# A change to a kernel

A Trainium2 kernel in raw Bass. Each change is traced through the code before it is run; then its result is given, and at the end why.

## The inputs

From the reference program:

~~~python
D_MODEL = 2048
BATCH = 1
SEQ = 512
DEPTH = 2
DEC_BATCH = 1
DEC_SEQ = 64
PAST_LEN = 512
CHUNK = 64
Q_BLOCK = 128
N_A_LAYERS = DEPTH // 2
N_B_LAYERS = DEPTH - N_A_LAYERS
FOX_HEADS = 16
FOX_HEAD_DIM = D_MODEL // FOX_HEADS
FOX_WIDTH = FOX_HEADS * FOX_HEAD_DIM
FOX_IN = 4 * FOX_WIDTH + FOX_HEADS
FOX_FORGET_BIAS = 3.0
MLA_HEADS = 16
Q_LORA_RANK = 512
KV_LORA_RANK = 512
QK_NOPE_DIM = 128
QK_ROPE_DIM = 64
V_HEAD_DIM = 128
MLA_WIDTH = MLA_HEADS * V_HEAD_DIM
MLA_IN = Q_LORA_RANK + MLA_WIDTH
MLA_SCALE = (QK_NOPE_DIM + QK_ROPE_DIM) ** -0.5
FOX_SCALE = FOX_HEAD_DIM ** -0.5
ROPE_THETA = 10000.0
NORM_EPS = 1e-6
NEG_INF = -1e30
kernel_name = 'yoco_fox_mla_streaming_encoder'
~~~

The reference program's inputs, by name, type and shape:

~~~text
x_prompt: float32 [1, 512, 2048]
x_sample: float32 [1, 64, 2048]
cache_fox_k: float32 [1, 1, 512, 16, 128]
cache_fox_v: float32 [1, 1, 512, 16, 128]
cache_fox_logf: float32 [1, 1, 512, 16]
cache_mla_ckv: float32 [1, 512, 512]
cache_mla_krope: float32 [1, 512, 64]
fox_norm_g: float32 [1, 2048]
fox_w_in: float32 [1, 2048, 8208]
fox_b_f: float32 [1, 16]
fox_q_norm_g: float32 [1, 128]
fox_k_norm_g: float32 [1, 128]
fox_w_out: float32 [1, 2048, 2048]
kv_norm_g: float32 [2048]
mla_w_dkv: float32 [2048, 576]
mla_ckv_norm_g: float32 [512]
mla_krope_norm_g: float32 [64]
mla_w_ukv: float32 [512, 16, 256]
mla_knope_norm_g: float32 [128]
mla_norm_g: float32 [1, 2048]
mla_w_in: float32 [1, 2048, 2560]
mla_qa_norm_g: float32 [1, 512]
mla_w_uq: float32 [1, 512, 16, 192]
mla_qnope_norm_g: float32 [1, 128]
mla_qrope_norm_g: float32 [1, 64]
mla_w_out: float32 [1, 2048, 2048]
~~~

## The kernel

This version passes the check below. Parts that the changes do not touch are left out, as marked.

~~~python
from collections import namedtuple
from contextlib import ExitStack
import numpy as np
import concourse.bass as bass
from concourse import mybir
F32 = mybir.dt.float32
F32R = mybir.dt.float32r
BF16 = mybir.dt.bfloat16
ALU = mybir.AluOpType
ACT = mybir.ActivationFunctionType
AX = mybir.AxisListType
P = 128
D_MODEL, SEQ, NEW, PAST = 2048, 512, 64, 512
HEADS, HD = 16, 128
LAT, ROPE = 512, 64
# ... lines 16 to 23 left out
TT = NT + 1
SM = NT
KT = D_MODEL // P
LT = LAT // P
UK = 2
RAW_FOX = 2
TIME = SEQ + PAST + NEW
SAMP = PAST + NEW
BR = HD + ROPE
class Sig:
    def __init__(self, sem, per=1, unit=1, credit=0, ahead=0):
        self.sem, self.per, self.unit, self.credit, self.ahead = sem, per, unit, credit, ahead
# ... lines 36 to 52 left out
class Core:
# ... lines 54 to 58 left out
        self.Y = self.X + 73728
        self.W = self.Y + 40960
        self.bank = [ctx.enter_context(nc.psum_tensor(f"bank{b}", [P, 512], F32)) for b in range(8)]
        self.used = []
    def at(self, name, shape, dt, offset):
        size = int(np.prod(shape[1:])) * (2 if dt == BF16 else 4)
        assert offset + size <= self.limit, (name, offset + size, self.limit)
        return self.nc.alloc_sbuf_tensor_at(name, list(shape), dt, offset=offset)
    def packer(self, offset):
        cur = [offset]
        def place(name, shape, dt=F32):
            t = self.at(name, shape, dt, cur[0])
            cur[0] += (int(np.prod(shape[1:])) * (2 if dt == BF16 else 4) + 63) // 64 * 64
            return t
        place.cur = cur
        return place
    def sem(self, name, per=1, unit=1, credit=0, ahead=0):
# ... lines 76 to 87 left out
class Gemm:
    def __init__(self, c, tag, src, steps_, units, kk, n, raw, act, gain, place, slots=2, wplace=None):
        self.slots = slots
        self.c, self.src, self.steps, self.units, self.kk, self.n, self.raws = c, src, steps_, units, kk, n, raw
        self.hi, self.lo, self.smp = act
        self.gain = gain
        assert units % raw == 0 or raw >= units * steps_
        self.raw = [place(f"{tag}_raw{i}", [P, kk, n]) for i in range(raw)]
        place = wplace or place
# ... lines 97 to 109 left out
        raw, hi = self.raw[u % self.raws], self.whi[u % self.slots]
# ... lines 111 to 117 left out
    def make_lo(self, eng, h, u):
        self.w_hi.wait(eng, h, u + 1)
        raw, hi, lo = self.raw[u % self.raws], self.whi[u % self.slots], self.wlo[u % self.slots]
        hi32 = hi[:].bitcast(F32)
        if self.gain is None:
            op = eng.tensor_tensor(lo[:], raw[:], hi32, ALU.subtract)
        else:
            for k in range(self.kk):
                K = u * self.kk + k
                op = eng.scalar_tensor_tensor(lo[:, k, :], raw[:, k, :], self.gain[:, K:K + 1], hi32[:, k, :],
                                              ALU.mult, ALU.subtract)
        op.then_inc(self.w_lo.sem, 1)
    def multiply(self, eng, h, u, t):
        out = self.c.bank[t][:, 0:self.n]
        whi, wlo = self.whi[u % self.slots], self.wlo[u % self.slots]
        first, last = u == 0, u == self.units - 1
        for k in range(self.kk):
# ... lines 135 to 138 left out
            else:
                pairs = [(self.smp[:, K, :], whi), (self.smp[:, K, :], wlo)]
            for i, (a, w) in enumerate(pairs):
                op = eng.matmul(out, a, w[:, k, :], start=(first and k == 0 and i == 0),
# ... lines 143 to 149 left out
class Transposer:
    def __init__(self, c, tag, src, act, ident, kt, banks=(0, 1, 2, 3), smp_banks=(4, 5), order=None):
        self.banks, self.smp_banks, self.order = banks, smp_banks, order
        self.c, self.src, self.ident, self.kt = c, src, ident, kt
        self.hi, self.lo, self.smp = act
# ... lines 155 to 170 left out
    def views(self, b, ks, s):
# ... lines 172 to 175 left out
        return src, self.smp[:, ks[0]:ks[0] + 4, 0:NEW], self.smp[:, ks[0]:ks[0] + 4, NEW:2 * NEW]
# ... lines 177 to 188 left out
    def act(self, eng, part=slice(None)):
        for i, b, ks, s, _ in self.jobs()[part]:
# ... lines 191 to 193 left out
    def dve(self, eng, part=slice(None)):
        for i, b, ks, s, _ in self.jobs()[part]:
            src, hi, lo = self.views(b, ks, s)
            eng.wait_ge(self.hi_out.sem, i + 1)
            eng.tensor_tensor(lo, src, hi.bitcast(F32), ALU.subtract).then_inc(self.lo_out.sem, 1)
class Front:
    AHEAD = {0: (1,), 6: (2, 3), 11: (4, 5), 16: (6, 7)}
    FORGET = {1: (0, 1), 2: (2, 3), 3: (4, 5), 4: (6, 7)}
# ... lines 202 to 210 stand in the diff
        self.one, self.F, self.nF = (place(f"a_{n}", [HEADS, TIME]) for n in ("one", "F", "nF"))
        place = c.packer(H.scratch)
        self.sq = [place(f"a_sq{i}", [P, UK, SEQ + NEW]) for i in range(2)]
        self.acc, self.sum = place("a_acc", [P, UK, SEQ + NEW]), place("a_sum", [P, SEQ + NEW])
        self.wf, self.wfs = place("a_wf", [P, KT, HEADS]), place("a_wfs", [P, KT, 48], F32R)
        self.rb = place("a_rb", [P, TT, HEADS])
        assert place.cur[0] <= H.scratch_end
        place = c.packer(free_at)
        self.lf = place("a_lf", [HEADS, TIME])
# ... lines 220 to 226 stand in the diff
        self.x_hi, self.x_lo, self.squared, self.added = s("a_x_hi"), s("a_x_lo"), s("a_squared"), s("a_added")
        self.wf_in, self.wf_g, self.wf_hi, self.wf_lo = s("a_wf_in"), s("a_wf_g"), s("a_wf_hi"), s("a_wf_lo")
        self.zero, self.decay_out = s("a_zero"), s("a_decay_out")
        self.f_mm, self.f_mv, self.f_sum = s("a_f_mm"), s("a_f_mv"), s("a_f_sum")
        self.ss_mm, self.ss_out, self.root, self.rows = s("a_ss_mm"), s("a_ss_out"), s("a_root"), s("a_rows")
        self.row_mm, self.scaled = s("a_row_mm"), s("a_scaled")
# ... lines 233 to 242 stand in the diff
            if u < G.raws:
                G.load(sp, 0, u)
            if u == 1:
# ... lines 246 to 248 left out
        sp.dma_start(K.ident[:], d["ident"]).then_inc(self.consts.sem, 16)
        for dst, name in K.loads:
            sp.dma_start(dst[:], d[name]).then_inc(self.consts.sem, 16)
        sp.dma_start(self.lf[:, SEQ:SEQ + PAST], d["cache_logf"]).then_inc(self.consts.sem, 16)
# ... lines 253 to 260 left out
    def pool(self, pool):
        pool.memset(self.ss[:], 1.0).then_inc(self.zero.sem, 1)
        pool.memset(self.half[:], -0.5).then_inc(self.zero.sem, 1)
        pool.memset(self.wfs[:].bitcast(F32), 0.0).then_inc(self.zero.sem, 1)
        pool.wait_ge(self.added.sem, self.UNITS - 1)
        pool.wait_ge(self.zero.sem, 3)
        pool.memset(self.one[:], 1.0).then_inc(self.zero.sem, 1)
        pool.wait_ge(self.ss_out.sem, 2)
# ... lines 269 to 281 stand in the diff
        k = slice(u * UK, (u + 1) * UK)
        act_.wait_ge(self.x_in[u].sem, 16)
        act_.activation(self.hi[:, k, :], self.xt[u][:, :, 0:SEQ], ACT.Copy)
        act_.activation(self.smp[:, k, 0:NEW], self.xt[u][:, :, SEQ:], ACT.Copy).then_inc(self.x_hi.sem, 1)
    def act_square(self, act_, u):
        if u >= 2:
            act_.wait_ge(self.added.sem, max(u - 2, 1))
        act_.activation(self.sq[u % 2][:], self.xt[u][:], ACT.Square).then_inc(self.squared.sem, 1)
    def act_forget_weights(self, act_):
        act_.wait_ge(self.wf_g.sem, 1)
        act_.wait_ge(self.zero.sem, 3)
        act_.activation(self.wfs[:, :, 0:HEADS], self.wf[:], ACT.Copy).then_inc(self.wf_hi.sem, 1)
    def act_logits(self, act_):
        b = self.c.bank
# ... lines 296 to 300 left out
    def act_soft(self, act_):
        act_.wait_ge(self.f_sum.sem, 6)
        act_.activation(self.e[:], self.e[:], ACT.Exp).then_inc(self.soft.sem, 1)
        act_.wait_ge(self.soft.sem, 1)
# ... lines 305 to 318 stand in the diff
                                 ALU.subtract).then_inc(G.w_lo.sem, 1)
    def dve_x(self, dve, u):
        k = slice(u * UK, (u + 1) * UK)
        dve.wait_ge(self.x_hi.sem, u + 1)
        dve.tensor_tensor(self.lo[:, k, :], self.xt[u][:, :, 0:SEQ], self.hi[:, k, :].bitcast(F32), ALU.subtract)
        dve.tensor_tensor(self.smp[:, k, NEW:2 * NEW], self.xt[u][:, :, SEQ:], self.smp[:, k, 0:NEW].bitcast(F32),
                          ALU.subtract).then_inc(self.x_lo.sem, 1)
    def dve_add(self, dve, u):
        dve.wait_ge(self.squared.sem, u + 1)
        if u == 1:
            dve.tensor_tensor(self.acc[:], self.sq[0][:], self.sq[1][:], ALU.add).then_inc(self.added.sem, 1)
        elif u > 1:
            dve.wait_ge(self.added.sem, u - 1)
            dve.tensor_tensor(self.acc[:], self.acc[:], self.sq[u % 2][:], ALU.add).then_inc(self.added.sem, 1)
        if u == self.UNITS - 1:
            dve.wait_ge(self.added.sem, u)
            dve.tensor_tensor(self.sum[:], self.acc[:, 0, :], self.acc[:, 1, :], ALU.add).then_inc(self.added.sem, 1)
    def dve_forget_weights(self, dve):
        gain = self.K.g_fox[:].rearrange("p (k o) -> p k o", o=1).broadcast_to([P, KT, HEADS])
# ... lines 338 to 340 left out
        dve.tensor_tensor(self.wfs[:, :, 32:48], self.wf[:], self.wfs[:, :, 0:HEADS].bitcast(F32),
                          ALU.subtract).then_inc(self.wf_lo.sem, 1)
    def dve_mean_squares(self, dve):
        dve.wait_ge(self.ss_mm.sem, 1)
        dve.wait_ge(self.zero.sem, 2)
# ... lines 346 to 361 left out
    def dve_soft(self, dve):
# ... lines 363 to 368 left out
        dve.wait_ge(self.consts.sem, self.n_const)
# ... lines 370 to 372 left out
    def dve_scan(self, dve):
        z, e, lf, F, one = self.z, self.e, self.lf, self.F, self.one
        dve.wait_ge(self.soft.sem, 2)
        dve.scalar_tensor_tensor(lf[:, 0:SEQ], z[:, 0:SEQ], 0.0, e[:, 0:SEQ], ALU.min, ALU.subtract).then_inc(self.logs.sem, 1)
        dve.scalar_tensor_tensor(lf[:, SEQ + PAST:], z[:, SEQ:], 0.0, e[:, SEQ:], ALU.min, ALU.subtract).then_inc(self.logs.sem, 1)
        dve.wait_ge(self.logs.sem, 2)
        dve.wait_ge(self.zero.sem, 4)
        dve.tensor_tensor_scan(F[:, 0:SEQ], one[:, 0:SEQ], lf[:, 0:SEQ], 0.0, ALU.mult, ALU.add).then_inc(self.scan.sem, 1)
# ... lines 381 to 386 stand in the diff
        pe.wait_ge(self.first_hi.sem, 2)
        for t in range(NT):
            pe.matmul(b[t][:, :], self.hi[:, 0, tile(t)], whi[:, 0, :], start=True, stop=False)
# ... lines 390 to 398 left out
        for k in range(UK):
            pe.matmul(b[SM][:, :], self.smp[:, k, :], whi[:, k, :], start=(k == 0), stop=False)
            op = pe.matmul(b[SM][:, :], self.smp[:, k, :], wlo[:, k, :], start=False, stop=False)
        op.then_inc(G.used.sem, 1)
    def pe_forget(self, pe, u):
# ... lines 404 to 406 left out
        for k in range(u * UK, (u + 1) * UK):
            for i, a in enumerate((self.hi, self.lo)):
                op = pe.matmul(b[5][0:48, :], self.wfs[:, k, :], a[:, k, :], start=(k == 0 and i == 0),
                               stop=(k == KT - 1 and i == 1))
        if u == self.UNITS - 1:
            op.then_inc(self.f_mm.sem, 1)
        for k in range(u * UK, (u + 1) * UK):
            op = pe.matmul(b[6][0:48, 0:2 * NEW], self.wfs[:, k, :], self.smp[:, k, :], start=(k == 0), stop=(k == KT - 1))
        if u == self.UNITS - 1:
            op.then_inc(self.f_mm.sem, 1)
    def pe_sums(self, pe):
        pe.wait_ge(self.added.sem, self.UNITS)
# ... lines 419 to 424 left out
    def pe_rows(self, pe):
        I = self.K.ident
        pe.wait_ge(self.rows.sem, 1)
        pe.wait_ge(self.consts.sem, self.n_const)
# ... lines 429 to 433 left out
class Consts:
    def __init__(self, c):
        self.base = (c.limit - 5568) // 64 * 64
        place = c.packer(self.base)
# ... lines 438 to 444 stand in the diff
        self.gq, self.gk = place("gq", [P, P]), place("gk", [P, P])
        self.rstd1, self.half_rstd1 = place("rstd1", [P, TT]), place("half_rstd1", [P, TT])
        self.rstd0 = place("rstd0", [P, TT])
        self.end = place.cur[0]
        assert self.end <= c.limit, (self.end, c.limit)
        self.loads = [(self.mask_fox, "mask_fox"), (self.g_kv, "g_kv"), (self.g_mla, "g_mla"), (self.g_qa, "g_qa"), (self.b_f, "b_f"),
                      (self.gq, "g_q"), (self.gk, "g_k")]
        self.o_fox = c.at("o_fox", [HD, HEADS, SEQ + NEW], F32, c.Y)
        self.act = (c.at("x_hi", [P, KT, SEQ], F32R, c.X), c.at("x_lo", [P, KT, SEQ], F32R, c.X + 32768),
                    c.at("x_smp", [P, KT, 2 * NEW], F32R, c.X + 65536))
class FoxHead:
    NAMES = ["new_qk", "q", "k", "s3", "s2", "s1", "s0", "sa", "sb", "p0", "p1", "p2", "p3", "pn", "g", "o", "on",
# ... lines 457 to 459 left out
    SPLITS = ["cache_k", "new_qk", "q", "k", "p0", "p1", "p2", "p3", "pn"]
    def __init__(self, c, K, place):
        self.c, self.K = c, K
        self.jobs = {n: (s, i) for i, (n, s) in enumerate(zip(self.NAMES, self.SLOTS))}
        self.slots = {False: dict(zip(self.NAMES, self.SLOTS)), True: dict(zip(self.NAMES, self.LAST))}
        self.raw = place("b_raw", [P, TT, 4, HD])
# ... lines 466 to 471 left out
        self.scratch = place.cur[0]
        self.qhi, self.qlo = place("b_qhi", [HD, SEQ], F32R), place("b_qlo", [HD, SEQ], F32R)
        self.khi, self.klo = place("b_khi", [HD, SEQ], F32R), place("b_klo", [HD, SEQ], F32R)
# ... lines 475 to 481 stand in the diff
                   for j, f in enumerate(self.first)]
        self.ptn = place("b_ptn", [P, TT, 2, NEW], F32R)
        self.on_lo, self.on_sum = place("b_on_lo", [NEW, 2, HD]), place("b_on_sum", [NEW, 2, HD])
        self.on = place("b_on", [P, HD])
# ... lines 486 to 490 left out
        self.decay_new = place("b_decay_new", [NEW, SAMP])
        self.mark = place("b_mark", [1, 6])
        self.sn_lo = self.qk2[0:NEW].rearrange("p t s d -> p (t s d)")[:, 0:SAMP]
# ... lines 494 to 500 left out
        self.sq = s("b_sq")
# ... lines 502 to 515 left out
        self.zero = s("b_zero")
# ... lines 517 to 536 left out
    def split_views(self, name):
# ... lines 538 to 545 left out
        if name == "pn":
            n = NT * NEW
            return [(b[:, 0:n].rearrange("p (t q) -> p t q", t=NT), self.ptn[:, 0:NT, 0, :], self.ptn[:, 0:NT, 1, :]),
                    (b[0:NEW, n:n + NEW], self.ptn[0:NEW, SM, 0, :], self.ptn[0:NEW, SM, 1, :])]
        if name[0] == "p":
            j = int(name[1])
            hi, lo = self.pt[j]
            a = j * P - self.first[j]
# ... lines 554 to 561 left out
        for src, hi, lo in self.split_views(name):
            op = eng.activation(hi, src, ACT.Copy)
        op.then_inc(self.hi_done.sem, 1)
    def dve_split(self, eng, g, name):
        self.hi_done.wait(eng, g, self.SPLITS.index(name) + 1)
        if name == "cache_k":
            eng.tensor_tensor(self.nklo[:, 0:PAST], self.ck[:], self.nkhi[:, 0:PAST].bitcast(F32),
                              ALU.subtract).then_inc(self.ck_lo.sem, 1)
            return
        for src, hi, lo in self.split_views(name):
            op = eng.tensor_tensor(lo, src, hi.bitcast(F32), ALU.subtract)
        self.release(op, name)
    def act_take(self, eng, h, t, gemm):
# ... lines 575 to 578 left out
        else:
            gemm.used.wait(eng, h, gemm.units)
            if isinstance(h, int) and h == 0:
                eng.wait_ge(self.zero.sem, 7)
# ... lines 583 to 587 left out
        raw = self.raw[0:NEW, SM, :, :].rearrange("p s d -> p (s d)")
# ... lines 589 to 591 left out
    def act_squares(self, eng, g):
        self.took_smp.wait(eng, g, 1)
        self.took.wait(eng, g, NT)
        for n, t in ((P, slice(0, NT)), (NEW, slice(SM, TT))):
            op = eng.activation(self.qk2[0:n, t, :, :], self.raw[0:n, t, 0:2, :], ACT.Square)
        op.then_inc(self.sq.sem, 1)
# ... lines 598 to 607 left out
    def act_exp(self, eng, g, name):
        b = self.bank(name)
        if name in ("sa", "sb"):
            i = ("sa", "sb").index(name)
            self.negmax.wait(eng, g, TT)
            op = eng.activation(self.pn[0:NEW, i * 288:(i + 1) * 288], b[0:NEW, 0:288], ACT.Exp, bias=self.nm[0:NEW, SM:TT],
# ... lines 614 to 628 left out
    def act_new_out_lo(self, eng, g):
        self.wait_ready(eng, g, "on")
# ... lines 631 to 635 left out
    def dve_sums(self, eng, g):
        self.sq.wait(eng, g, 1)
# ... lines 638 to 703 left out
    def dve_new_out(self, eng, g):
        self.on_moved.wait(eng, g, 1)
        src = self.bank("on")[0:NEW, 0:256].rearrange("p (a d) -> p a d", a=2)
        self.release(eng.tensor_tensor(self.on_sum[:], src, self.on_lo[:], ALU.add), "on")
        self.wait_out_of(eng, g, "on")
        eng.tensor_tensor(self.on[0:NEW, :], self.on_sum[:, 0, :], self.on_sum[:, 1, :], ALU.add).then_inc(self.on_added.sem, 1)
        self.on_added.wait(eng, g, 1)
        eng.tensor_tensor(self.on[0:NEW, :], self.on[0:NEW, :], self.gate[0:NEW, SM, :], ALU.mult).then_inc(self.on_added.sem, 2)
    def pe_job(self, eng, g, name):
        K, b = self.K, self.bank(name)
# ... lines 714 to 736 left out
        elif name == "pn":
            self.wait_out_of(eng, g, "sb")
            for t in range(TT):
                op = turn_new(eng, b, t, self.pn[:, t * P:(t + 1) * P], K.ident)
# ... lines 741 to 745 left out
        elif name == "o":
# ... lines 747 to 749 left out
            for j in range(NT):
                f = self.first[j]
                for m, (x, y) in enumerate(three(self.v[:, j, 0, :], self.v[:, j, 1, :], *self.pt[j])):
                    op = eng.matmul(b[:, f:], x, y[:, :], start=(j == 0 and m == 0), stop=(j == NT - 1 and m == 2))
        elif name == "on":
            self.wait_out_of(eng, g, "pn")
            self.v_lo.wait(eng, g, 1)
            for t in range(TT):
                v = self.cvs[:, t, :, :] if t < SM else self.v[:, SM, :, :]
                op = eng.matmul(b[:, 0:256], self.ptn[:, t, :, :].rearrange("p a q -> p (a q)"),
# ... lines 760 to 764 left out
        elif name == "ont":
            self.on_added.wait(eng, g, 3)
            op = turn_new(eng, b, 0, self.on[:], K.ident)
        self.end(op, name)
Engines = namedtuple("Engines", "sync gpsimd scalar vector tensor")
def block_b(c, K, proj, heads_over, c_over, follow):
    nc, d = c.nc, c.dram
    place = c.packer(c.W)
    act = K.act
    G = Gemm(c, "b", d["w_fox"], HEADS, KT // UK, UK, 512, RAW_FOX, act, K.g_fox, place)
    H = FoxHead(c, K, place)
    A = Front(c, K, H, place.cur[0])
# ... lines 777 to 779 left out
    zero = H.zero
    rest = follow()
    with nc.Block() as block:
        @block.sync
        def _(sp):
            def body(h, last, g):
                for u in range(U):
                    if h is not None and not (last and u + R >= U) and not (g is None and u + R in A.WEIGHTS.values()):
# ... lines 788 to 805 left out
                if h is not None:
# ... lines 807 to 813 left out
                    else:
                        A.sp_end(sp)
# ... lines 816 to 819 left out
                    sp.dma_start(H.decay_new[:], row[:, SEQ:].broadcast_to([NEW, SAMP])).then_inc(H.decay_in.sem, 16)
                    if g is None:
                        A.sp_logf(sp)
            A.sp_start(sp, G)
# ... lines 824 to 831 left out
            sp.wait_ge(A.out.sem, 32)
            sp.sem_inc(heads_over.sem, 1)
            heads_over.wait(sp, 0, 4)
            proj.sp(sp)
            sp.sem_inc(c_over.sem, 1)
            c_over.wait(sp, 0, 4)
# ... lines 838 to 847 stand in the diff
            pool.tensor_scalar(K.gq[:], K.gq[:], FOX_SCALE, None, ALU.mult).then_inc(zero.sem, 1)
            def head(g):
                if isinstance(g, int) and g == 0:
# ... lines 851 to 861 left out
            pool.wait_ge(zero.sem, 9)
# ... lines 863 to 872 left out
        def _(act_):
            def body(h, last, g):
                for s in range(5 * U):
                    if g is None:
                        for u in A.AHEAD.get(s, ()):
                            A.act_x(act_, u)
# ... lines 879 to 881 left out
                    if g is None:
                        if s == 0:
                            A.act_square(act_, 0)
                        for u in A.AHEAD.get(s, ()):
                            A.act_square(act_, u)
                        if s == 0:
                            A.act_forget_weights(act_)
                        if s == 26:
                            A.act_logits(act_)
                            A.act_soft(act_)
# ... lines 892 to 900 left out
                    if g is not None:
# ... lines 902 to 910 left out
                        for name, slot in H.slots[h is None].items():
                            if slot + 1 == s:
# ... lines 913 to 924 left out
                                elif name == "on":
# ... lines 926 to 935 left out
                    if h is not None and s >= 5 * (U - 1) + 1:
                        t = s - 5 * (U - 1) - 1
                        if t == 0 and g is None:
                            act_.wait_ge(A.root.sem, 1)
# ... lines 940 to 946 left out
            A.act_first(act_, G)
            body(0, False, None)
            act_.wait_ge(zero.sem, 9)
# ... lines 950 to 963 left out
        def _(dve):
            for bank_free in H.free:
                bank_free.grant(dve)
            dve.memset(K.one_col[:], 1.0).then_inc(A.ones.sem, 1)
            def body(h, last, g):
                for s in range(5 * U):
                    if g is None:
                        for u in A.AHEAD.get(s, ()):
                            A.dve_x(dve, u)
                        if s == 26:
                            A.dve_mean_squares(dve)
# ... lines 975 to 978 left out
                    if g is None:
                        for u in A.AHEAD.get(s, ()):
                            A.dve_add(dve, u)
                        if s == 0:
                            A.dve_forget_weights(dve)
                        if s == 26:
                            A.dve_rows(dve)
                            A.dve_logits(dve)
                            A.dve_soft(dve)
                        if s == 31:
                            A.dve_scan(dve)
# ... lines 990 to 995 left out
                    if g is not None:
# ... lines 997 to 1007 left out
                        for name, slot in H.slots[h is None].items():
                            if slot + 1 == s:
# ... lines 1010 to 1019 left out
                                elif name == "on":
                                    H.dve_new_out(dve, g)
                                elif name == "ont" and h is None:
                                    proj.split_new_lo(dve, U - 1)
                                    proj.G.make_lo(dve, 1, 0)
                        if s == H.slots[h is None]["sb"] + 3:
# ... lines 1026 to 1032 stand in the diff
            with dve.Fori(1, HEADS - 1) as h:
                body(h, False, h - 1)
            body(HEADS - 1, True, HEADS - 2)
            body(None, True, HEADS - 1)
# ... lines 1037 to 1047 left out
        def _(pe):
            def body(h, last, g):
                for s in range(5 * U):
                    u, t = s // 5, s % 5
                    if h is not None:
# ... lines 1053 to 1057 left out
                            else:
                                H.took_smp.wait(pe, g, 1)
                        if g is None and t == 0 and u:
                            pe.wait_ge(A.x_lo.sem, u + 1)
# ... lines 1062 to 1067 stand in the diff
                                A.pe_forget(pe, v)
                            if u == 4:
                                A.pe_sums(pe)
                        if g is None and (u, t) == (5, 2):
                            A.pe_rows(pe)
# ... lines 1073 to 1084 left out
            pe.wait_ge(zero.sem, 9)
# ... lines 1086 to 1091 left out
class OutProj:
    def __init__(self, c, K, tag, w, o, act, resid, base, finish, raw, lead, gplace=None, fplace=None):
        self.c, self.o, self.act, self.resid, self.lead = c, o, act, resid, lead
        self.ahead, self.rows_ahead = None, 0
        place = c.packer(base)
        self.G = Gemm(c, tag, w, D_MODEL // 512, KT // UK, UK, 512, raw, act, None, gplace or place)
# ... lines 1098 to 1107 left out
    def split_hi(self, act_, u):
        hi, _, smp = self.act
        k = slice(u * UK, (u + 1) * UK)
        act_.activation(hi[:, k, :], self.o[:, k, 0:SEQ], ACT.Copy)
        act_.activation(smp[:, k, 0:NEW], self.o[:, k, SEQ:SEQ + NEW], ACT.Copy).then_inc(self.hi_o.sem, 1)
        self.G.make_hi(act_, 0, u)
    def split_o_hi(self, act_, u):
        hi, _, smp = self.act
        k = slice(u * UK, (u + 1) * UK)
        act_.activation(hi[:, k, :], self.o[:, k, 0:SEQ], ACT.Copy)
        act_.activation(smp[:, k, 0:NEW], self.o[:, k, SEQ:SEQ + NEW], ACT.Copy).then_inc(self.hi_o.sem, 1)
    def split_rows_hi(self, act_, u):
        k = slice(u * UK, (u + 1) * UK)
        act_.activation(self.act[0][:, k, :], self.o[:, k, 0:SEQ], ACT.Copy).then_inc(self.hi_o.sem, 1)
    def split_new_hi(self, act_, u):
        k = slice(u * UK, (u + 1) * UK)
        act_.activation(self.act[2][:, k, 0:NEW], self.o[:, k, SEQ:SEQ + NEW], ACT.Copy).then_inc(self.hi_o.sem, 1)
    def split_rows_lo(self, dve, u):
        hi, lo, _ = self.act
        k = slice(u * UK, (u + 1) * UK)
        dve.wait_ge(self.hi_o.sem, u + 1)
        dve.tensor_tensor(lo[:, k, :], self.o[:, k, 0:SEQ], hi[:, k, :].bitcast(F32), ALU.subtract).then_inc(self.lo_o.sem, 1)
    def split_new_lo(self, dve, u):
        smp = self.act[2]
        k = slice(u * UK, (u + 1) * UK)
        dve.wait_ge(self.hi_o.sem, u + 2)
        dve.tensor_tensor(smp[:, k, NEW:2 * NEW], self.o[:, k, SEQ:SEQ + NEW], smp[:, k, 0:NEW].bitcast(F32),
                          ALU.subtract).then_inc(self.lo_o.sem, 1)
    def split_o_lo(self, eng, u):
        hi, lo, smp = self.act
        k = slice(u * UK, (u + 1) * UK)
        eng.wait_ge(self.hi_o.sem, u + 1)
        for i in range(u * UK, (u + 1) * UK):
            eng.tensor_tensor(lo[:, i, :], self.o[:, i, 0:SEQ], hi[:, i, :].bitcast(F32), ALU.subtract)
        eng.tensor_tensor(smp[:, k, NEW:2 * NEW], self.o[:, k, SEQ:SEQ + NEW], smp[:, k, 0:NEW].bitcast(F32),
                          ALU.subtract).then_inc(self.lo_o.sem, 1)
    def split_lo(self, dve, u):
        hi, lo, smp = self.act
        k = slice(u * UK, (u + 1) * UK)
        dve.wait_ge(self.hi_o.sem, u + 1)
        dve.tensor_tensor(lo[:, k, :], self.o[:, k, 0:SEQ], hi[:, k, :].bitcast(F32), ALU.subtract)
        dve.tensor_tensor(smp[:, k, NEW:2 * NEW], self.o[:, k, SEQ:SEQ + NEW], smp[:, k, 0:NEW].bitcast(F32),
                          ALU.subtract).then_inc(self.lo_o.sem, 1)
# ... lines 1151 to 1216 left out
        G, F, U, N, bank, tmp = self.G, self.finish, self.G.units, self.G.steps, self.c.bank, self.tmp
# ... lines 1218 to 1254 left out
class FinishC:
    def __init__(self, c, K, tag, place, rows_out):
        self.c, self.K, self.rows_out = c, K, rows_out
        self.x1 = c.at("x1", [P, TT, D_MODEL], F32, c.Y)
        self.sq = place("c_squares", [P, TT, 512])
        self.ss4, self.ss2, self.ss = place("c_ss4", [P, TT, 4]), place("c_ss2", [P, TT, 2]), place("c_ss", [P, TT])
        self.half = place("c_half", [P, TT])
        self.T = Transposer(c, "c", self.x1, K.act, K.ident, KT, banks=(5, 6), smp_banks=(7,))
        self.squared = c.sem("c_squared", TT)
# ... lines 1264 to 1274 left out
    def pool(self, pool):
# ... lines 1276 to 1279 left out
        K = self.K
        pool.wait_ge(self.init.sem, 2)
        pool.wait_ge(self.squared.sem, 4 * TT)
# ... lines 1283 to 1291 left out
    def act_step(self, act_, n):
        if n == 0:
            act_.wait_ge(self.init.sem, 2)
        for t in range(TT):
            self.rows_out.wait(act_, n, t + 1)
            if n:
                self.squared.wait(act_, n - 1, t + 1)
            act_.activation(self.sq[0:rows(t), t, :], self.x1[0:rows(t), t, n * 512:(n + 1) * 512], ACT.Square,
                            accum_out=self.ss4[0:rows(t), t, n:n + 1]).then_inc(self.squared.sem, 1)
# ... lines 1301 to 1383 left out
    H = ROPE // 2
# ... lines 1385 to 1393 left out
def stage_de(c, K, S, fin, Gd, Gf):
    d = c.dram
    at0 = S.base
    place = c.packer(at0)
# ... lines 1398 to 1406 left out
    place = c.packer(S.late_at + 13824)
    raw = place("d_raw", [P, TT, LAT + ROPE])
    sq = c.at("d_sq", [P, TT, LAT + ROPE], F32, S.late_at)
# ... lines 1410 to 1414 left out
    place = c.packer(S.late_at)
# ... lines 1416 to 1481 left out
    def act_squares(act_, g):
        e_took_smp.wait(act_, g, 1)
        e_took.wait(act_, g, NT)
        act_.activation(e_sq[:], e_raw[g % 2][:], ACT.Square).then_inc(e_sqd.sem, 1)
# ... lines 1486 to 1500 left out
    def sync(sp):
        Gd.load(sp, 1, 1)
        sp.wait_ge(fin.stored.sem, 8 * 16)
        sp.wait_ge(fin.squared.sem, 4 * TT)
# ... lines 1505 to 1538 left out
        tail.sp = finish
# ... lines 1540 to 1570 left out
    def scalar(act_):
# ... lines 1572 to 1612 left out
        for j, (G, n) in enumerate(seq):
            for u in left(G, n):
                if u >= left(G, n).start + lead(G, n):
                    G.make_hi(act_, n, u)
                if G is Gm and n < 2 and u == 1:
# ... lines 1618 to 1620 left out
                    act_.activation(sq[:, :, 0:w], raw[:, :, 0:w], ACT.Square).then_inc(sqd.sem, 1)
# ... lines 1622 to 1648 left out
    def vector(dve):
# ... lines 1650 to 1675 left out
        for j, (G, n) in enumerate(seq):
            for u in left(G, n):
                if u >= left(G, n).start + lead(G, n):
                    G.make_lo(dve, n, u)
                if G is Gm and n < 2 and u == 2:
# ... lines 1681 to 1683 left out
                    dve.tensor_reduce(ss[:, 0:TT], sq[:, :, 0:LAT], AX.X, ALU.add).then_inc(sums.sem, 1)
# ... lines 1685 to 1724 left out
                if (G, n, u) == (Ge, 7, 3):
                    dve.wait_ge(past_hi.sem, 2)
                    dve.tensor_tensor(S.pc[1][:], pc[:], S.pc[0][:].bitcast(F32), ALU.subtract).then_inc(past_lo.sem, 1)
# ... lines 1728 to 1779 left out
class MlaHead:
# ... lines 1781 to 1794 left out
        self.c, self.K, self.S = c, K, S
        self.G = G
        place = c.packer(S.f_base)
# ... lines 1798 to 1801 left out
        place = c.packer(S.base)
# ... lines 1803 to 1806 left out
        self.on = place("f_on", [P, HD])
        assert place.cur[0] <= S.gate_at
        place = c.packer(S.queries_at)
# ... lines 1810 to 1817 left out
        place = xplace
# ... lines 1819 to 1821 left out
        self.pn = place("f_pn", [P, TT * P])
        self.first = [0, P, 2 * P, 3 * P]
        self.pt = [(place(f"f_pt{j}hi", [P, SEQ - f], F32R), place(f"f_pt{j}lo", [P, SEQ - f], F32R))
                   for j, f in enumerate(self.first)]
        self.ptn = place("f_ptn", [P, TT, 2, NEW], F32R)
# ... lines 1827 to 1839 left out
        self.squared = s("f_squared", 2)
# ... lines 1841 to 1851 left out
        self.zero = s("f_zero")
# ... lines 1853 to 1906 left out
        hi, lo = self.pt[j]
        a = j * P - self.first[j]
        return [(b[:, j * P:], hi[:, a:], lo[:, a:])]
    def pe_tile(self, eng, h, tau, par):
        S, G = self.S, self.G
        whi, wlo = G.whi[par], G.wlo[par]
        bank = self.c.bank[tau // 2]
# ... lines 1914 to 1932 left out
        K, S, b, v = self.K, self.S, self.bank(name), self.v_own[par]
# ... lines 1934 to 2037 left out
    def act_keys(self, eng, h, b):
# ... lines 2039 to 2042 left out
        if b % 2:
            op.then_inc(self.squared.sem, 1)
# ... lines 2045 to 2047 left out
    def act_new_keys(self, eng, h):
        if isinstance(h, int) and h == 0:
            eng.wait_ge(self.zero.sem, 9)
# ... lines 2051 to 2058 left out
    def dve_weights(self, eng, h, par):
        G = self.G
        G.w_hi.wait(eng, h, 1)
        eng.tensor_tensor(G.wlo[par][:], G.raw[0][:], G.whi[par][:].bitcast(F32), ALU.subtract).then_inc(G.w_lo.sem, 1)
# ... lines 2063 to 2068 left out
    def act_values(self, eng, h, b, par):
        src, hi, _ = self.value_views(b, par)
        op = eng.activation(hi, src, ACT.Copy)
        op.then_inc(self.v_hi.sem, 1)
    def dve_job(self, eng, g, name, dst):
# ... lines 2074 to 2099 left out
        elif name == "on":
# ... lines 2101 to 2104 left out
            eng.tensor_tensor(self.on[0:NEW, :], self.on_sum[:, 0, :], self.on_sum[:, 1, :], ALU.add).then_inc(self.on_added.sem, 1)
            self.on_added.wait(eng, g, 1)
            eng.tensor_tensor(self.on[0:NEW, :], self.on[0:NEW, :], self.gate[0:NEW, SM, :], ALU.mult).then_inc(self.on_added.sem, 2)
# ... lines 2108 to 2124 left out
    def dve_sums(self, eng, h, half):
        a, z = self.HALF[half].start, self.HALF[half].stop
        self.squared.wait(eng, h, half + 1)
# ... lines 2128 to 2135 left out
    def dve_values(self, eng, h, b, par):
        self.v_hi.wait(eng, h, b + 1)
        src, hi, lo = self.value_views(b, par)
        eng.tensor_tensor(lo, src, hi.bitcast(F32), ALU.subtract).then_inc(self.v_lo.sem, 1)
def block_f(c, K, S, G, tail):
# ... lines 2141 to 2143 left out
    H = MlaHead(c, K, S, G, xplace)
    assert xplace.cur[0] <= c.Y, (xplace.cur[0], c.Y)
    place, low = c.packer(S.late_at), c.packer(c.Y)
# ... lines 2147 to 2192 left out
    def gpsimd(pool):
# ... lines 2194 to 2197 left out
        pool.memset(H.ss[:], 1.0).then_inc(H.zero.sem, 1)
        pool.memset(H.rs[:], 1.0).then_inc(H.zero.sem, 1)
        pool.memset(H.half[:], -0.5).then_inc(H.zero.sem, 1)
        tail.last_e.used.wait(pool, HEADS // 2 - 1, LT)
        for x in (H.ptn[:], H.v_past[:, NT, :, :], H.nqr[:], H.pn[:], H.on[:], H.k[:, 2 * NT, :]):
            pool.memset(x.bitcast(F32), 0.0).then_inc(H.zero.sem, 1)
        pool.wait_ge(H.zero.sem, 9)
# ... lines 2205 to 2230 left out
    def scalar(act_):
# ... lines 2232 to 2283 left out
        act_.wait_ge(H.zero.sem, 1)
        body(0, False, None, 0)
        act_.wait_ge(H.zero.sem, 9)
# ... lines 2287 to 2292 left out
    def vector(dve):
# ... lines 2294 to 2296 left out
        def body(h, last, g, par):
            for name in H.order(h):
# ... lines 2299 to 2313 left out
                elif name[0] != "T":
# ... lines 2315 to 2347 left out
        dve.wait_ge(H.zero.sem, 9)
# ... lines 2349 to 2355 left out
    def tensor(pe):
        def body(h, last, g, par):
            for name in H.order(h):
# ... lines 2359 to 2366 left out
                elif name[0] != "T":
# ... lines 2368 to 2381 left out
        pe.wait_ge(H.zero.sem, 9)
# ... lines 2383 to 2389 left out
def program(nc, dram):
    with ExitStack() as ctx:
        c = Core(nc, ctx, dram)
        K = Consts(c)
        proj = OutProj(c, K, "c", dram["w_out1"], K.o_fox, K.act, dram["x"], c.W, FinishC, raw=RAW_FOX, lead=KT // UK)
# ... lines 2395 to 2397 left out
        def follow():
            c.old = c.used
            S = Shared(c)
            Gd = Gemm(c, "d", dram["w_dkv"], 2, KT // UK, UK, 288, 2, K.act, K.g_kv, c.packer(S.late_at))
# ... lines 2402 to 2409 left out
def unit_layout(w, cols, units, kk):
    k, n = w.shape
    return w.reshape(units, kk, P, n // cols, cols).transpose(3, 0, 2, 1, 4)
def lay_out(a):
    g = {n: np.asarray(v) for n, v in a.items()}
    out = {}
    rows_ = np.zeros((TT * P, D_MODEL), np.float32)
    rows_[:SEQ], rows_[SEQ:SEQ + NEW] = g["x_prompt"][0], g["x_sample"][0]
    out["x"] = rows_.reshape(TT, P, D_MODEL).transpose(1, 0, 2)
    w = g["fox_w_in"][0]
# ... lines 2420 to 2426 stand in the diff
    out["b_f"] = g["fox_b_f"][0].reshape(HEADS, 1)
    out["g_q"] = np.broadcast_to(g["fox_q_norm_g"][0], (P, HD))
    out["g_k"] = np.broadcast_to(g["fox_k_norm_g"][0], (P, HD))
    out["cache_logf"] = g["cache_fox_logf"][0, 0].T
    out["cache_k"] = g["cache_fox_k"][0, 0].transpose(1, 2, 0)
# ... lines 2432 to 2437 stand in the diff
    out["w_uq"] = unit_layout(g["mla_w_uq"][0].reshape(LAT, HEADS * BR), 2 * BR, LT, 1)
    for n, k in (("g_ckv", "mla_ckv_norm_g"), ("g_kr", "mla_krope_norm_g"), ("g_kn", "mla_knope_norm_g")):
        out[n] = np.broadcast_to(g[k], (P, g[k].shape[-1]))
    for n, k in (("g_qr", "mla_qrope_norm_g"), ("g_qn", "mla_qnope_norm_g")):
        out[n] = np.broadcast_to(g[k][0], (P, g[k].shape[-1]))
    out["w_ukv"] = unit_layout(g["mla_w_ukv"].reshape(LAT, HEADS * 2 * HD), 2 * HD, 1, LT)
    out["w_out2"] = unit_layout(g["mla_w_out"][0], 512, KT // UK, UK)
    out["cache_ckv"] = g["cache_mla_ckv"][0].T.reshape(LT, P, PAST).transpose(1, 0, 2)
    out["cache_kr"] = g["cache_mla_krope"][0].T
    pos = np.arange(TT * P, dtype=np.float32)
    pos[SEQ:] += PAST - SEQ
    inv = np.float32(THETA) ** (-np.arange(ROPE // 2, dtype=np.float32) / np.float32(ROPE // 2))
    ang = (pos[:, None] * inv[None, :]).astype(np.float32).reshape(TT, P, ROPE // 2).transpose(1, 0, 2)
    out["cos"], out["sin"] = (np.broadcast_to(f(ang)[:, None], (P, 2, TT, ROPE // 2)) for f in (np.cos, np.sin))
    r = np.arange(P)
    out["ident"] = np.eye(P, dtype=np.float32)
    out["mask_fox"] = np.where(r[None, :] > r[:, None], MASKED, 0.0).astype(np.float32)
    return {n: np.ascontiguousarray(v) for n, v in out.items()}
# ... lines 2456 to 2469 left out
def tokens(x):
    flat = np.moveaxis(x, 0, 1).reshape((TT * P,) + x.shape[2:])
    return flat[:SEQ], flat[SEQ:SEQ + NEW]
def kernel(**inputs):
# ... lines 2474 to 2482 left out
    heads = lambda x: [h[None, None] for h in tokens(np.asarray(x).transpose(1, 2, 0, 3))]
    (y_p, y_s), (c_p, c_s), (kr_p, kr_s) = (tokens(np.asarray(r[n])) for n in ("out_y", "out_ckv", "out_kr"))
    lf = np.asarray(r["out_logf"]).T
# ... lines 2486 to 2489 left out
~~~

## The check

Each version is built for the chip and then run in the instruction-level simulator with its race detector on. The run must end, and the outputs must be finite and agree with the reference within bounds. A version can fail by a data race, a semaphore race, a deadlock, NaN or inf, wrong values, a read of memory that it has not written, or a refusal by the build. The simulator fills memory that was never written with NaN and refuses most reads of bytes that still belong to an earlier tile.

## Change 1, to the kernel above

~~~diff
--- before.py
+++ after.py
@@ -202,9 +202,10 @@
     WEIGHTS = {3: 2, 5: 3}
     UNITS = KT // UK
     def __init__(self, c, K, H, free_at):
-        self.c, self.K = c, K
+        self.c, self.K, self.H = c, K, H
         self.hi, self.lo, self.smp = K.act
-        self.xt = [c.at(f"a_xt{u}", [P, UK, SEQ + NEW], F32, c.Y + u * 4608) for u in range(self.UNITS)]
+        self.xt = [c.at(f"a_xt{u}", [P, UK, SEQ + NEW], F32, c.Y + (self.UNITS - 1 - u) * 4608) for u in range(self.UNITS)]
+        self.first = c.at("a_first", [P, SEQ + NEW + KT], F32, K.gain_at - (SEQ + NEW) * 4)
         place = c.packer(c.Y)
         self.fb, self.fbs = place("a_fb", [HEADS, SEQ]), place("a_fbs", [HEADS, 3, NEW])
         self.z, self.e = place("a_z", [HEADS, SEQ + NEW]), place("a_e", [HEADS, SEQ + NEW])
@@ -220,7 +221,7 @@
         self.ss, self.half = place("a_ss", [P, TT]), place("a_half", [P, TT])
         assert place.cur[0] <= K.base, (place.cur[0], K.base)
         s = c.sem
-        self.gain_in, self.consts = s("a_gain_in"), s("a_consts")
+        self.consts = s("a_consts")
         self.first_x, self.first_w, self.first_hi, self.first_lo = (s(f"a_first_{n}") for n in ("x", "w", "hi", "lo"))
         self.ones = s("a_ones")
         self.x_in = [s(f"a_x_in{u}") for u in range(self.UNITS)]
@@ -233,10 +234,9 @@
         self.soft, self.logs, self.scan, self.f_neg, self.out = (s(f"a_{n}") for n in ("soft", "logs", "scan", "f_neg", "out"))
     def sp_start(self, sp, G):
         K, d = self.K, self.c.dram
-        sp.dma_start(self.xt[0][:, 0, :], d["xt"][0][:, 0, :]).then_inc(self.first_x.sem, 16)
+        sp.dma_start(self.first[:], d["x_first"]).then_inc(self.first_x.sem, 16)
         sp.dma_start(G.raw[0][:, 0, :], G.src[0, 0][:, 0, :]).then_inc(self.first_w.sem, 16)
-        sp.dma_start(K.g_fox[:], d["g_fox"]).then_inc(self.gain_in.sem, 16)
-        sp.dma_start(self.xt[0][:, 1, :], d["xt"][0][:, 1, :]).then_inc(self.x_in[0].sem, 16)
+        sp.dma_start(self.xt[0][:, 0, :], d["xt"][0][:, 1, :]).then_inc(self.x_in[0].sem, 16)
         sp.dma_start(G.raw[0][:, 1, :], G.src[0, 0][:, 1, :]).then_inc(G.arrived[0].sem, 16)
         for u in range(1, self.UNITS):
             sp.dma_start(self.xt[u][:], d["xt"][u]).then_inc(self.x_in[u].sem, 16)
@@ -269,13 +269,13 @@
         pool.tensor_tensor(self.K.rstd0[:], self.ss[:], self.half[:], ALU.pow).then_inc(self.root.sem, 1)
     def act_first(self, act_, G):
         act_.wait_ge(self.first_x.sem, 16)
-        act_.activation(self.hi[:, 0, :], self.xt[0][:, 0, 0:SEQ], ACT.Copy).then_inc(self.first_hi.sem, 1)
+        act_.activation(self.hi[:, 0, :], self.first[:, 0:SEQ], ACT.Copy).then_inc(self.first_hi.sem, 1)
         act_.wait_ge(self.first_w.sem, 16)
-        act_.wait_ge(self.gain_in.sem, 16)
         act_.activation(G.whi[0][:, 0, :], G.raw[0][:, 0, :], ACT.Copy, scale=G.gain[:, 0:1]).then_inc(self.first_hi.sem, 1)
         act_.wait_ge(self.x_in[0].sem, 16)
-        act_.activation(self.hi[:, 1, :], self.xt[0][:, 1, 0:SEQ], ACT.Copy)
-        act_.activation(self.smp[:, 0:UK, 0:NEW], self.xt[0][:, :, SEQ:], ACT.Copy).then_inc(self.x_hi.sem, 1)
+        act_.activation(self.hi[:, 1, :], self.xt[0][:, 0, 0:SEQ], ACT.Copy)
+        act_.activation(self.smp[:, 0, 0:NEW], self.first[:, SEQ:SEQ + NEW], ACT.Copy)
+        act_.activation(self.smp[:, 1, 0:NEW], self.xt[0][:, 0, SEQ:], ACT.Copy).then_inc(self.x_hi.sem, 1)
         G.arrived[0].wait(act_, 0, 1)
         act_.activation(G.whi[0][:, 1, :], G.raw[0][:, 1, :], ACT.Copy, scale=G.gain[:, 1:2]).then_inc(G.w_hi.sem, 1)
     def act_x(self, act_, u):
@@ -305,14 +305,17 @@
         act_.activation(self.e[:], self.e[:], ACT.Ln, bias=self.K.one_col[0:HEADS, :]).then_inc(self.soft.sem, 1)
     def dve_first(self, dve, G):
         x, hi32, whi32 = self.xt[0], self.hi[:].bitcast(F32), G.whi[0][:].bitcast(F32)
+        dve.wait_ge(self.first_x.sem, 16)
         dve.wait_ge(self.first_hi.sem, 1)
-        dve.tensor_tensor(self.lo[:, 0, :], x[:, 0, 0:SEQ], hi32[:, 0, :], ALU.subtract)
+        dve.tensor_tensor(self.lo[:, 0, :], self.first[:, 0:SEQ], hi32[:, 0, :], ALU.subtract)
         dve.wait_ge(self.first_hi.sem, 2)
         dve.scalar_tensor_tensor(G.wlo[0][:, 0, :], G.raw[0][:, 0, :], G.gain[:, 0:1], whi32[:, 0, :], ALU.mult,
                                  ALU.subtract).then_inc(self.first_lo.sem, 1)
         dve.wait_ge(self.x_hi.sem, 1)
-        dve.tensor_tensor(self.lo[:, 1, :], x[:, 1, 0:SEQ], hi32[:, 1, :], ALU.subtract)
-        dve.tensor_tensor(self.smp[:, 0:UK, NEW:2 * NEW], x[:, :, SEQ:], self.smp[:, 0:UK, 0:NEW].bitcast(F32),
+        dve.tensor_tensor(self.lo[:, 1, :], x[:, 0, 0:SEQ], hi32[:, 1, :], ALU.subtract)
+        dve.tensor_tensor(self.smp[:, 0, NEW:2 * NEW], self.first[:, SEQ:SEQ + NEW], self.smp[:, 0, 0:NEW].bitcast(F32),
+                          ALU.subtract)
+        dve.tensor_tensor(self.smp[:, 1, NEW:2 * NEW], x[:, 0, SEQ:], self.smp[:, 1, 0:NEW].bitcast(F32),
                           ALU.subtract).then_inc(self.x_lo.sem, 1)
         G.w_hi.wait(dve, 0, 1)
         dve.scalar_tensor_tensor(G.wlo[0][:, 1, :], G.raw[0][:, 1, :], G.gain[:, 1:2], whi32[:, 1, :], ALU.mult,
@@ -381,6 +384,11 @@
         dve.tensor_tensor_scan(F[:, SEQ:], one[:, SEQ:], lf[:, SEQ:], 0.0, ALU.mult, ALU.add).then_inc(self.scan.sem, 1)
         dve.wait_ge(self.scan.sem, 2)
         dve.tensor_scalar(self.nF[:], F[:], -1.0, None, ALU.mult).then_inc(self.f_neg.sem, 1)
+    def pe_idle(self, pe):
+        zeros = self.H.ptn[:].rearrange("p t a q -> p (t a q)")
+        pe.wait_ge(self.H.zero.sem, 1)
+        for _ in range(8):
+            pe.matmul(self.c.bank[7][:, :], zeros[:, 0:P], zeros[:, 0:512], start=True, stop=True)
     def pe_first(self, pe, G):
         b, whi, wlo = self.c.bank, G.whi[0], G.wlo[0]
         tile = lambda t: slice(t * P, (t + 1) * P)
@@ -438,7 +446,9 @@
         self.c = c
         self.ident = place("ident", [P, P])
         self.mask_fox = place("mask_fox", [P, P])
-        self.g_fox, self.g_kv, self.g_mla = (place(n, [P, KT]) for n in ("g_fox", "g_kv", "g_mla"))
+        self.gain_at = c.Y + KT // UK * 4608
+        self.g_fox = c.at("g_fox", [P, KT], F32, self.gain_at)
+        self.g_kv, self.g_mla = (place(n, [P, KT]) for n in ("g_kv", "g_mla"))
         self.g_qa = place("g_qa", [P, LT])
         self.b_f = place("b_f", [HEADS, 1])
         self.one_col = place("one_col", [P, 1])
@@ -475,7 +485,7 @@
         self.nq = place("b_nq", [HD, 2 * NEW], F32R)
         self.nkhi, self.nklo = place("b_nkhi", [HD, SAMP], F32R), place("b_nklo", [HD, SAMP], F32R)
         self.p = [place(f"b_p{i}", [P, (i + 1) * P]) for i in range(NT)]
-        self.pn, _ = c.at("b_pn", [P, TT * P], F32, c.Y + 36864), place("b_scratch_rest", [P, SAMP])
+        self.pn, _ = c.at("b_pn", [P, TT * P], F32, c.Y + 36928), place("b_scratch_rest", [P, SAMP])
         self.scratch_end = place.cur[0]
         self.first = [0, P, 2 * P, 3 * P]
         self.pt = [(place(f"b_pt{j}hi", [P, SEQ - f], F32R), place(f"b_pt{j}lo", [P, SEQ - f], F32R))
@@ -838,10 +848,11 @@
             rest.sync(sp)
         @block.gpsimd
         def _(pool):
+            pool.memset(H.ptn[:].bitcast(F32), 0.0).then_inc(zero.sem, 1)
             pool.memset(H.ss[:], 1.0).then_inc(zero.sem, 1)
             pool.memset(H.rs[:], 1.0).then_inc(zero.sem, 1)
             pool.memset(H.half[:], -0.5).then_inc(zero.sem, 1)
-            for x in (H.ptn[:], H.v[:, SM, :, :], H.raw[:, SM, 0:2, :], H.on[:], H.pn[:]):
+            for x in (H.v[:, SM, :, :], H.raw[:, SM, 0:2, :], H.on[:], H.pn[:]):
                 pool.memset(x.bitcast(F32), 0.0).then_inc(zero.sem, 1)
             A.pool(pool)
             pool.wait_ge(A.consts.sem, A.n_const)
@@ -1026,7 +1037,6 @@
                             H.dve_scale_gate(dve, g)
                 if h is not None:
                     H.dve_take(dve, h)
-            dve.wait_ge(A.gain_in.sem, 16)
             A.dve_first(dve, G)
             body(0, False, None)
             dve.wait_ge(zero.sem, 9)
@@ -1062,6 +1072,7 @@
                         if g is not None or u:
                             G.multiply(pe, h, u, t)
                         elif t == 0:
+                            A.pe_idle(pe)
                             A.pe_first(pe, G)
                         if g is None and t == SM:
                             for v in A.FORGET.get(u, ()):
@@ -2420,7 +2431,6 @@
     blocks = w[:, :4 * D_MODEL].reshape(D_MODEL, 4, HEADS, HD).transpose(0, 2, 1, 3).reshape(D_MODEL, HEADS * 4 * HD)
     out["w_fox"] = unit_layout(blocks, 512, KT // UK, UK)
     out["w_f"] = w[:, 4 * D_MODEL:].reshape(KT, P, HEADS).transpose(1, 0, 2)
-    out["g_fox"] = g["fox_norm_g"][0].reshape(KT, P).T
     out["g_kv"] = g["kv_norm_g"].reshape(KT, P).T
     out["g_mla"] = g["mla_norm_g"][0].reshape(KT, P).T
     out["g_qa"] = g["mla_qa_norm_g"][0].reshape(LT, P).T
@@ -2432,6 +2442,7 @@
     out["cache_v"] = g["cache_fox_v"][0, 0].reshape(NT, P, HEADS, HD).transpose(2, 1, 0, 3)
     xt = np.concatenate([g["x_prompt"][0], g["x_sample"][0]]).T
     out["xt"] = xt.reshape(KT // UK, UK, P, SEQ + NEW).transpose(0, 2, 1, 3)
+    out["x_first"] = np.concatenate([xt[0:P], g["fox_norm_g"][0].reshape(KT, P).T], axis=1)
     out["w_out1"] = unit_layout(g["fox_w_out"][0], 512, KT // UK, UK)
     out["w_dkv"] = unit_layout(g["mla_w_dkv"], 288, KT // UK, UK)
     out["w_mla"] = unit_layout(g["mla_w_in"][0], 512, KT // UK, UK)
~~~

### Trace

1. Hunks in order.
 - Front.__init__: stores `self.H`; reverses the `xt[u]` offsets; adds `a_first` [128, 592] at `K.gain_at - 2304`.
 - Semaphore `gain_in` is dropped.
 - `sp_start`: one DMA `x_first` into `first`; the `g_fox` DMA goes; `xt[0][:, 0, :]` takes row 1.
 - `act_first` and `dve_first`: k=0 operands come from `first`, k=1 from `xt[0][:, 0]`; the sample splits become two operations each.
 - `pe_idle`: 8 matmuls of `H.ptn` zeros into bank 7 after `zero` reaches 1.
 - Consts: `g_fox` moves to Y+36864.
 - FoxHead: `b_pn` moves from Y+36864 to Y+36928.
 - Pool: the `ptn` memset becomes the first one.
 - Vector block: the `gain_in` wait is gone. PE body: `A.pe_idle(pe)` goes before `pe_first`.
 - `lay_out`: `g_fox` out, `x_first` in.

2. Addresses relative to Y. `gain_at` = 8*4608 = 36864. `xt[0]` is at 7*4608 = 32256, ending at 36864; its row 0 is 32256..34560 and its row 1 is 34560..36864. `first` starts at 36864 - 576*4 = 34560 and ends at 34560 + 592*4 = 36928. So `first[:, 0:576]` is exactly row 1 of `xt[0]`, and `first[:, 576:592]` is exactly `K.g_fox` (64 bytes). `xt[1]` ends at 32256. `b_pn` is 5*128*4 = 2560 bytes, 36928..39488, inside the 40960 before W. `o_fox` is 16*576*4 = 36864 bytes and ends where `g_fox` starts. The Consts packer loses 64 bytes, so its assert only loosens.

3. Does the gain survive until the last head needs it? Gemm b reads `K.g_fox` for every head. The writers of Y that are printed are `xt`, the Front scratch (ending at 20480), `o_fox` (ending at 36864), `pn` (from 36928) and `x1`. The pool's early `memset` of `H.pn` starts at 36928, so it misses both the gain and the DMA of `first`. `x1` covers the gain, but it also covers `o_fox`, the operand of that projection, and its writes over the gain belong to the stage behind `heads_over`. Gemm b has ended by then. The gain is safe among printed buffers. Whether a left-out line places something at 39424..39488 cannot be seen.

4. Who writes the aliases before their first reads? `K.g_fox` is written only through `first`. On ACT, `act_.wait_ge(self.first_x.sem, 16)` opens `act_first`, ahead of `scale=G.gain[:, 0:1]`. On DVE, `dve.wait_ge(self.first_x.sem, 16)` opens `dve_first`, ahead of the `scalar_tensor_tensor` and of all later `make_lo` and `dve_forget_weights`. One DMA raises `first_x` by 16, and the Trainium skill's DMA page says only the full 16 means that all data landed. Both engines wait for 16, and no other DMA adds to it. The removed `gain_in` waits are therefore replaced on both engines that had them.

5. Is `xt[0]`, now holding [k1, k0], read anywhere that needs the order? `act_square(act_, 0)` reads all of it into `sq[0]`. `dve_add` adds `sq[0]` and `sq[1]` slot by slot, and the final operation adds `acc[:, 0, :]` and `acc[:, 1, :]`, so the swap changes nothing but rounding order. ACT has waited for both `first_x` and `x_in[0]` by then, so both rows are present. `act_x` and `dve_x` run for u = 1..7 only (`AHEAD`). No printed reader is order-sensitive.

6. Values of the split. `hi[:, 0]` is from `first[:, 0:SEQ]`, and `hi[:, 1]` from `xt[0][:, 0, 0:SEQ]`, which the DMA filled from `d["xt"][0][:, 1, :]`. `smp[:, 0, 0:NEW]` takes `first[:, 512:576]`, not the gain columns; `smp[:, 1, 0:NEW]` takes `xt[0][:, 0, 512:]`. `dve_first` subtracts the same pairs. `x_hi` is raised by the last of three ACT operations; the PSUM page calls the ScalarE and VectorE queues strict FIFO, so its increment follows the two before it. `x_lo` still gains exactly 1. On the host, `xt[0:P]` is [128, 576] and the gain [128, 16]: 592 columns, matching `a_first`.

7. Front scratch against the reversed `xt`. Offsets: `fb` 0..2048, `fbs` to 2816, `z` to 5120, `e` to 7424, `one` to 11776, `F` to 16128, `nF` to 20480. Formerly `fb` lay over `xt[0]`; now it lies over `xt[7]`, the last unit read. Could a write come before those reads?
 - `one` now lies over `xt[6]` (4608..9216) and `xt[5]` (9216..13824). Pool waits `added` >= 7. `added` becomes 7 in `dve_add(7)`, after `squared` >= 8, so every ACT read (`act_x`, then square, in queue order) is over. DVE's `dve_x(6)` and `dve_x(7)` are issued in the first loop at s=16, before `dve_add(6)` and `dve_add(7)` in the second; `dve_add(7)` also waits for `added` 6. The DVE reads of `xt[5]` and `xt[6]` precede the increment on the same FIFO engine.
 - `fb`, `fbs`, `z`, `e` are filled from s=26. DVE has passed `squared` >= 8 at s=16 and its own `dve_x(7)` comes earlier. If ACT writes `fb` in the left-out lines of `act_logits`, it must follow the logits matmuls, whose unit 7 needs `lo[:, 14:16]`, produced by the operations that read `xt[7]`. The wait itself is in left-out lines of `pe_forget`, but those matmuls need it already.
 - `F` and `nF` are written at s=31, later still. This closes.

8. `pe_idle` operands. `ptn` is [128, 5, 2, 64] F32R, flattened contiguously to 640. The stationary is 128x128 and the moving operand 128x512, at the maximum. The output is bank 7, 512 fp32, one bank. Zeros written through `bitcast(F32)` and then used as F32R occur already for `wfs`, whose columns 16:32 go through matmul untouched after the memset. No NaN arises: the whole of `ptn` is memset.

9. The wait `zero` >= 1. Pool's printed order is now ptn 1, ss 2, rs 3, half 4, v 5, raw 6, on 7, pn 8, and the scaling of `gq` later. All printed increments are Pool's and queue FIFO, so 1 means `ptn`. The GPSIMD page warns that consecutive Pool instructions are no barrier between cores, but completion needs all eight cores, and PE waits on that semaphore. `zero` >= 7 in `act_take` still covers `raw` (6), which did not move. `zero` >= 9 covers the same set. Pool waits on nothing before the memset, so no cycle forms.

10. Does `ptn` overlap anything live early? It is placed after `scratch_end`, so `a_sq`, `acc`, `wf` do not touch it, and Front's third packer starts at `free_at`, after FoxHead. Its next writers are the `pn` splits of head 0, which follow PE's own `pn` transposes, later on the same PE queue than the idle matmuls.

11. Bank 7. The idle matmuls are PE's first work in `body(0, False, None)`, at u=0, t=0, and run once. No reader exists yet. Later use of bank 7 must start with a PE write, which lands in issue order (the PSUM page: matmuls complete in program order), and evacuation waits on that later matmul. Each idle matmul is `start=True, stop=True`, so no group stays open. Leftover set bits matter only if a later group lacked `start`; the printed groups begin with it.

12. Weighing. No printed line gives a fault. The riskiest new access is the read of `K.g_fox` through a name other than the one the DMA filled; it closes on `first_x` >= 16 on ACT and DVE and on 34560 + 2368 = 36928. Next is `one` over `xt[5]` and `xt[6]`, closed by `pool.wait_ge(self.added.sem, self.UNITS - 1)`. What remains is an unseen tenant of Y+39424..39488 or an unseen use of `gain_in`. The forecast is a pass.

Verdict before the run: it passes the check (chance of passing: 85 in 100).

### Result

The version read memory that it had not written, or went out of bounds.

~~~text
RuntimeError: Attempt to read data for sbuf tensor g_fox_51 (id: 8) accessed memory that's potentially conflicting with
  - a_first_143 (line 66, 
~~~

## Trying a fix

The message is cut, but it names the tensor being read, `g_fox_51`, and the tensor it conflicts with, `a_first_143`. Step 4 showed that `K.g_fox` is written only through `first`, and step 12 counted that safe once `first_x` reached 16. The wait orders the read, but the bytes were written under another tensor's name. The `c.at("g_fox"...)` line set this off: it put a separate allocation at Y+36864, inside `a_first`, Y+34560..36928. `act_square` has the same slip: it reads all of `xt[0]`, Y+32256..36864, whose row 1 was filled only through `a_first`. A repair must give writer and readers one allocation. Making the row, the first row and the gain views of one tensor mends both readers, and keeps the combined DMA and every address.

~~~diff
--- before.py
+++ after.py
@@ -205,6 +205,7 @@
         self.c, self.K, self.H = c, K, H
         self.hi, self.lo, self.smp = K.act
-        self.xt = [c.at(f"a_xt{u}", [P, UK, SEQ + NEW], F32, c.Y + (self.UNITS - 1 - u) * 4608) for u in range(self.UNITS)]
-        self.first = c.at("a_first", [P, SEQ + NEW + KT], F32, K.gain_at - (SEQ + NEW) * 4)
+        self.xt = [K.x_gain[:, 0:UK * (SEQ + NEW)].rearrange("p (k n) -> p k n", k=UK)]
+        self.xt += [c.at(f"a_xt{u}", [P, UK, SEQ + NEW], F32, c.Y + (self.UNITS - 1 - u) * 4608) for u in range(1, self.UNITS)]
+        self.first = K.x_gain[:, SEQ + NEW:UK * (SEQ + NEW) + KT]
         place = c.packer(c.Y)
         self.fb, self.fbs = place("a_fb", [HEADS, SEQ]), place("a_fbs", [HEADS, 3, NEW])
@@ -235,5 +236,5 @@
     def sp_start(self, sp, G):
         K, d = self.K, self.c.dram
-        sp.dma_start(self.first[:], d["x_first"]).then_inc(self.first_x.sem, 16)
+        sp.dma_start(self.first[:, :], d["x_first"]).then_inc(self.first_x.sem, 16)
         sp.dma_start(G.raw[0][:, 0, :], G.src[0, 0][:, 0, :]).then_inc(self.first_w.sem, 16)
         sp.dma_start(self.xt[0][:, 0, :], d["xt"][0][:, 1, :]).then_inc(self.x_in[0].sem, 16)
@@ -287,5 +288,5 @@
         if u >= 2:
             act_.wait_ge(self.added.sem, max(u - 2, 1))
-        act_.activation(self.sq[u % 2][:], self.xt[u][:], ACT.Square).then_inc(self.squared.sem, 1)
+        act_.activation(self.sq[u % 2][:], self.xt[u][:, :, :], ACT.Square).then_inc(self.squared.sem, 1)
     def act_forget_weights(self, act_):
         act_.wait_ge(self.wf_g.sem, 1)
@@ -338,5 +339,5 @@
             dve.tensor_tensor(self.sum[:], self.acc[:, 0, :], self.acc[:, 1, :], ALU.add).then_inc(self.added.sem, 1)
     def dve_forget_weights(self, dve):
-        gain = self.K.g_fox[:].rearrange("p (k o) -> p k o", o=1).broadcast_to([P, KT, HEADS])
+        gain = self.K.g_fox[:, :].rearrange("p (k o) -> p k o", o=1).broadcast_to([P, KT, HEADS])
         dve.wait_ge(self.wf_in.sem, 16)
         dve.tensor_tensor(self.wf[:], self.wf[:], gain, ALU.mult).then_inc(self.wf_g.sem, 1)
@@ -448,5 +449,6 @@
         self.mask_fox = place("mask_fox", [P, P])
         self.gain_at = c.Y + KT // UK * 4608
-        self.g_fox = c.at("g_fox", [P, KT], F32, self.gain_at)
+        self.x_gain = c.at("a_first", [P, UK * (SEQ + NEW) + KT], F32, self.gain_at - UK * (SEQ + NEW) * 4)
+        self.g_fox = self.x_gain[:, UK * (SEQ + NEW):UK * (SEQ + NEW) + KT]
         self.g_kv, self.g_mla = (place(n, [P, KT]) for n in ("g_kv", "g_mla"))
         self.g_qa = place("g_qa", [P, LT])
~~~

The combined tensor has 2 * 576 + 16 = 1168 floats, 4672 bytes from Y+32256 to Y+36928, so no address moves. The gain and both rows of `xt[0]` are now read under the name the DMAs fill, after the same waits. The risks are a left-out use that needs a tensor handle instead of a view, and `o_fox` later overwriting the tensor's first 4608 bytes while its gain tail is still read. Byte-wise ownership would allow that, so a pass is likely. Chance of passing: 80 in 100.

The patched version failed with a data race.

~~~text
RaceCondition: Single-core race (core 0)
WRITE(a_fb_142) without proper synchronization with prior op READ(a_xt7_141) which is Activation instruction #37, but this WRITE is only synchronized with Activation instructions through #35.
Prior Instruction I-1334 : ACT Activation wait:S[a_added]>=5 out=[dt.float32@a_sq1_150_set:[[1152, 128], [1, 1152]]] in=[dt.float32@a_xt7_141_set:[[1152, 128], [1, 1152]], 0, 1, 0] func=ActivationFunctionType.Square  update:S[a_squared]++1
Current Instruction I-1344 : ACT Activation wait:S[a_f_mm]>=2 out=[dt.float32@a_fb_142_set:[[512, 16], [1, 512]]] in=[dt.float32@bank5_set+16384:[[512, 16], [1, 512]], 0, 1, 0] func=ActivationFunctionType.Copy  update:S[a_f_mv]++1
~~~

### A second try, on top of the first

The run shows the first fault gone: no refusal over `g_fox`, and a race that it hid now shows. In change 1, the line that reverses the `xt` offsets put `a_xt7` at Y+0..4608, where `a_fb` takes Y+0..2048. ACT's Copy I-1344 into `a_fb`, in the part of `act_logits` left out, waits for `a_f_mm` >= 2 and is ordered with ACT only through #35. I-1334, `act_square` of unit 7, is #37. Step 7 argued that the logits matmuls need `lo` from unit 7, but that chain covers `act_x` and `dve_x`, not the later square, and the check does not count ACT's queue order as synchronization. ACT must wait for `squared` to reach `self.UNITS`. For the overlays written by DVE and Pool, `dve_add(7)` already supplies that wait.

~~~diff
--- before.py
+++ after.py
@@ -294,4 +294,5 @@
         act_.activation(self.wfs[:, :, 0:HEADS], self.wf[:], ACT.Copy).then_inc(self.wf_hi.sem, 1)
     def act_logits(self, act_):
+        act_.wait_ge(self.squared.sem, self.UNITS)
         b = self.c.bank
         act_.wait_ge(self.f_mm.sem, 2)
~~~

`act_square` raises `squared` once per unit, eight in all, the last at s=16, so the wait at s=26 is met by earlier ACT work and cannot deadlock. It orders all squares before every write of `act_logits`. DVE's later writes to `z`, `e`, `F` and `nF` likely follow its own `xt` reads through `x_lo`, PE, `f_mm` and `f_mv`, though some of these waits are left out. The remaining risk is a further race over the reversed units or bank 7. Chance of passing: 80 in 100.

The patched version passed the check.

The run confirms that the wait on `squared` clears the race over `a_fb`; the patched version was not run on a chip. The patch cures it by ordering the copy after the last square. Against the first fault, the first try only changes the allocation through which the bytes are named; the addresses, copies and waits of change 1 stay. No overlap visible in the printed lines is given up, and the combined DMA and the idle matmuls stay. In `act_logits`, a wait for `added` at `self.UNITS - 1` would also serve, since `dve_add(7)` waits for all eight squares. The `act_square` alias was never tested alone. The tries place the copy in left-out lines of `act_logits`, as a guess that its waits and operands support.

## Why change 1 failed

Two rules decide the case. By the first message and the stated check, most reads of bytes must go through the allocation they were written through, or a view of it. Before the change `g_fox` and both rows of `xt[0]` each had a DMA under their own names.

By the second message, ACT's queue order does not count as synchronization between an earlier activation's read and a later activation's write of the same bytes under another name. Before the change `fb` lay over `xt[0]`. `act_square(act_, 2)` waits for `added` at 1, which `dve_add(1)` raises only after two squares, so the square of `xt[0]` was already ordered. No such wait on ACT follows the square of unit 7.

The first fault would not harm a chip: addresses and bytes agree, and both engines wait for the full 16. For the second, the PSUM page calls ScalarE's queue strict FIFO, so harm there is unlikely, though no run shows it.

The trace in hindsight. Step 4 closed too early. Its sentence "`K.g_fox` is written only through `first`" is true and names the fault, but the step closes on the semaphore waits. Step 12 closes the same read on the waits and on 34560 + 2368 = 36928. That address equality is the conflict itself, so its "No printed line gives a fault" is false. Ordering was proved; ownership was assumed. The two separate `c.at` calls, read beside the check's text, showed it before the run.

Step 5 repeats the error: "both rows are present" is true of the bytes, but no printed write reaches row 1 of `xt[0]` under that name. The patched version removes that alias too.

Step 7's "This closes" is false for `fb`. It saw that `fb` had moved from `xt[0]` to `xt[7]`, and that DVE waits for `squared` at 8. For a write by ACT, however, it followed only the chain through `lo`, which says nothing of ACT's own later square of unit 7. For `one` it did include the squares, and that part holds.

To carry over. When a change writes one allocation and reads the same bytes through a second allocation at an overlapping offset, check that each read uses the allocation that was written, or a slice of it; a correct wait and matching addresses do not satisfy this simulator. When a change moves buffers under a later overlay, list every reader of each moved buffer, on the writer's own engine too, and find the wait that orders the last read of each engine.
